# A change to a kernel

A Trainium2 kernel in raw Bass. Each change is traced through the code before it is run; then its result is given, and at the end why.

## The inputs

From the reference program:

~~~python
D_MODEL = 1024
BATCH = 1
SEQ = 256
DEPTH = 2
N_EVEN = (DEPTH + 1) // 2
N_ODD = DEPTH // 2
ROPE_THETA = 10000.0
NORM_EPS = 1e-6
MLA_HEADS = 8
MLA_Q_LORA = 384
MLA_KV_LORA = 256
MLA_NOPE = 64
MLA_ROPE = 32
MLA_V = 64
ATTN_Q_BLOCK = 128
MOBA_HEADS = 8
MOBA_HEAD_DIM = 64
MOBA_BLOCK = 256
MOBA_TOPK = 3
MOBA_Q_CHUNK = 32
MOBA_QKV = 3 * MOBA_HEADS * MOBA_HEAD_DIM
SPLIT_POINTS = (MLA_Q_LORA, MLA_Q_LORA + MLA_KV_LORA, MLA_Q_LORA + MLA_KV_LORA + MLA_ROPE)
D_IN_PROJ = MLA_Q_LORA + MLA_KV_LORA + MLA_ROPE + MOBA_QKV
D_MIX = MLA_HEADS * MLA_V + MOBA_HEADS * MOBA_HEAD_DIM
CONV_WIDTH = 31
PEER_HEADS = 8
PEER_N_KEYS = 128
PEER_N_EXPERTS = PEER_N_KEYS * PEER_N_KEYS
PEER_D_KEY = 256
PEER_D_HALF = PEER_D_KEY // 2
PEER_TOPK = 16
PEER_TOKEN_CHUNK = 128
kernel_name = "hybrid_mla_moba_conformer_peer"
~~~

The reference program's inputs, by name, type and shape:

~~~text
x: float32 [1, 256, 1024]
positions: int32 [1, 256]
norm_mix: float32 [2, 1024]
norm_ffn: float32 [2, 1024]
norm_final: float32 [1024]
attn_w_in: float32 [1, 1024, 2208]
mla_q_norm: float32 [1, 384]
mla_w_uq: float32 [1, 384, 768]
mla_kv_norm: float32 [1, 256]
mla_w_ukv: float32 [1, 256, 1024]
attn_w_out: float32 [1, 1024, 1024]
conv_w_in: float32 [1, 1024, 2048]
conv_b_in: float32 [1, 2048]
conv_w_dw: float32 [1, 31, 1024]
conv_b_dw: float32 [1, 1024]
conv_ln_g: float32 [1, 1024]
conv_ln_b: float32 [1, 1024]
conv_w_out: float32 [1, 1024, 1024]
conv_b_out: float32 [1, 1024]
peer_w_q: float32 [2, 1024, 2048]
peer_subkeys: float32 [2, 8, 2, 128, 128]
peer_u: float32 [2, 16384, 1024]
peer_v: float32 [2, 16384, 1024]
~~~

## The kernel

This version passes the check below. Parts that the changes do not touch are left out, as marked.

~~~python
from contextlib import ExitStack, contextmanager
import numpy as np
import concourse.bass as bass
from concourse import mybir
P = 128
SEQ, D = 256, 1024
TILES = SEQ // P
KD = D // P
LAYERS = 2
EPS = 1e-6
THETA = 10000.0
HEADS = 8
Q_LORA, KV_LORA, NOPE, ROPE, VD = 384, 256, 64, 32, 64
# ... lines 14 to 19 left out
D_IN = OFF_MQ + 3 * MOBA
NQ = HEADS * QK
TAPS = 31
KEYS, TOPK, HALF = 128, 16, 128
EXPERTS = KEYS * KEYS
RING = 8
NF = ROPE // 2 + HD // 2
PHASES = LAYERS * TILES
SLOTS = HEADS * TOPK
CHUNK = 512
PROJ_CHUNKS = [(n, min(CHUNK, D_IN - n)) for n in range(0, D_IN, CHUNK)]
ATTN_HEADS = 2 * HEADS
C_MIX = 0
C_BIN = C_MIX + LAYERS * KD
C_BDW = C_BIN + 2 * KD
C_LNG = C_BDW + KD
C_LNB = C_LNG + KD
C_QN = C_LNB + KD
C_KVN = C_QN + Q_LORA // P
C_TAPS = C_KVN + KV_LORA // P
# ... lines 40 to 43 left out
N_PROJ, N_NORM = 2 + len(PROJ_CHUNKS), 2
J_C, J_U, J_KV, J_QT, J_KT, J_MQT, J_MKT, J_HEAD = 0, 2, 4, 6, 8, 10, 11, 12
J_OT = J_HEAD + 3 * ATTN_HEADS
J_W = J_OT + 2
N_MIX = J_W + 2
J_GLU, J_ACC, J_Z, J_CW = 2, 2 + KD, 4 + KD, 6 + KD
N_CONV = J_CW + 2
PROJ_AT = [0, N_PROJ]
MIX_AT = [2 * N_PROJ, 2 * N_PROJ + N_MIX + N_NORM]
NORM_AT = [MIX_AT[0] + N_MIX, MIX_AT[1] + N_MIX]
CONV_AT = [NORM_AT[1] + N_NORM, NORM_AT[1] + 2 * N_NORM + N_CONV]
NORM_AT += [CONV_AT[0] + N_CONV, CONV_AT[1] + N_CONV]
BANKS = 3
def build(nc, x_in, pos_in, cols_in, const_in, mask_in, w_in, w_uq, w_ukv, w_out, c_in, c_out, c_bout,
# ... lines 58 to 61 left out
    with ctx:
        def sb(name, words, dt=f32):
            return ctx.enter_context(nc.sbuf_tensor(name, [P, words], dt))
        def sem(name):
            return ctx.enter_context(nc.semaphore(name))
# ... lines 67 to 69 left out
        iota16 = sb("iota16", TOPK)
        inv = sb("inv", NF)
# ... lines 72 to 92 stand in the diff
        arena = sb("arena", max(sum(size.values()), sum(conv_size.values())))
        at, part = 0, {}
# ... lines 95 to 118 left out
        cout = part["cout"].rearrange("p (k n) -> p k n", k=KD)
        cbias = part["cb"]
        uT = part["uT"].rearrange("p (c t) -> p c t", c=KD)
        acc = part["acc"].rearrange("p (c t) -> p c t", c=KD)
# ... lines 123 to 125 left out
        q_t, q_T, eq = qq[:, 0:2 * P], qq[:, 2 * P:4 * P], qq
        sc = sb("sc", 2 * KEYS)
# ... lines 128 to 153 left out
        qpsum = ctx.enter_context(nc.psum_tensor("qpsum", [P, CHUNK], f32))
        tpsum = ctx.enter_context(nc.psum_tensor("tpsum", [P, CHUNK], f32))
        spsum = ctx.enter_context(nc.psum_tensor("spsum", [P, CHUNK], f32))
        banks = [ctx.enter_context(nc.psum_tensor(f"bank{b}", [P, CHUNK], f32)) for b in range(BANKS)]
        consts_in = sem("consts_in")
        x_loaded = [sem(f"x_loaded{t}") for t in range(TILES)]
        win_in = [sem(f"win_in{n}") for n in range(len(PROJ_CHUNKS))]
        uq_in, ukv_in, wout_in = sem("uq_in"), sem("ukv_in"), sem("wout_in")
        wq_loaded, gain_in = sem("wq_loaded"), sem("gain_in")
        cin_in = [sem(f"cin_in{j}") for j in range(4)]
        cout_in = sem("cout_in")
        out_sent = sem("out_sent")
        bank_full = [sem(f"bank_full{b}") for b in range(BANKS)]
        bank_free = [sem(f"bank_free{b}") for b in range(BANKS)]
        dve_step, act_step = sem("dve_step"), sem("act_step")
        hn_ready, xn_ready = sem("hn_ready"), sem("xn_ready")
        cn_ready, rope_ready, qpe_ready = sem("cn_ready"), sem("rope_ready"), sem("qpe_ready")
        max_ready, o_ready, x_mixed = sem("max_ready"), sem("o_ready"), sem("x_mixed")
        sig_ready, acc_ready, z_ready, half_done = sem("sig_ready"), sem("acc_ready"), sem("z_ready"), sem("half_done")
        q_ready, q_copied, qT_ready, qT_copied = sem("q_ready"), sem("q_copied"), sem("qT_ready"), sem("qT_copied")
        s_ready, s_copied = sem("s_ready"), sem("s_copied")
        routed = [sem(f"routed{i}") for i in range(TOPK // RING)]
        best_ready, exp_ready, g_ready, g_taken = sem("best_ready"), sem("exp_ready"), sem("g_ready"), sem("g_taken")
        dot_ready, diag_ready, v_used = sem("dot_ready"), sem("diag_ready"), sem("v_used")
        ring_free, settled = sem("ring_free"), sem("settled")
        row_in = [sem(f"row_in{b}") for b in range(RING)]
        y_taken, final_ready, id_ready = sem("y_taken"), sem("final_ready"), sem("id_ready")
        def full(eng, j):
            eng.wait_ge(bank_full[j % BANKS], j // BANKS + 1)
        def emptied(eng, j):
            eng.wait_ge(bank_free[j % BANKS], j // BANKS + 1)
# ... lines 185 to 191 left out
        def settle(eng):
            eng.sem_inc(settled, 1)
        class Own:
            def __init__(self, eng, signal):
                self.eng, self.sem, self.n, self.turn = eng, signal, 0, 0
            def did(self, ins):
                ins.then_inc(self.sem, 1)
                self.n += 1
            def wait(self, back=0):
                self.eng.wait_ge(self.sem, self.turn + (self.n - back))
            def then(self, ins):
                self.did(ins)
                self.wait()
            @contextmanager
            def loop(self, i, times, per):
                start = self.n
                self.turn = i * per
# ... lines 209 to 214 stand in the diff
            sp.dma_start(xt(0), x_in[0:P, :]).then_inc(x_loaded[0], 16)
            for dst, src in ((ident[:, :], const_in[:, K_ID:K_ID + P]), (iota16[:, :], const_in[:, K_IOTA:K_IOTA + TOPK]),
                             (inv[:, :], const_in[:, K_INV:K_INV + NF]), (cols[:, :], cols_in[:, :]),
                             (eq[:, 0:SEQ], mask_in[:, :]), (posi[:, :], pos_in[:, :])):
                sp.dma_start(dst, src).then_inc(consts_in, 16)
            w_in_ = w_in.rearrange("(k p) n -> p k n", p=P)
            for c, (n, w) in enumerate(PROJ_CHUNKS):
                sp.dma_start(win_[c], w_in_[:, :, n:n + w]).then_inc(win_in[c], 16)
                if c == 0:
                    sp.dma_start(xt(1), x_in[P:SEQ, :]).then_inc(x_loaded[1], 16)
# ... lines 225 to 256 stand in the diff
                    for j in range(4):
# ... lines 258 to 270 stand in the diff
            sp.wait_ge(out_sent, 16 * TILES)
        @block.gpsimd
        def _(pool):
            pool.sem_inc(ring_free, RING)
            for p in range(PHASES):
                with pool.Fori(0, HEADS) as h:
                    for k in range(TOPK):
                        if k % RING == 0:
                            pool.wait_ge(routed[k // RING], h + (p * HEADS + 1))
# ... lines 280 to 282 left out
                        pool.indirect_dma_start(
                            out=ring[:, b * 2 * D:(b + 1) * 2 * D], out_offset=None, in_=table[:, :],
                            in_offset=bass.IndirectOffsetOnAxis(ap=idx[k // RING][:, b:b + 1], axis=0)).then_inc(row_in[b], 16)
        @block.tensor
        def _(pe):
# ... lines 288 to 294 left out
            def turn_over(j, src):
                for i in range(2):
                    transposes(j + i, [src[:, (4 * i + k) * P:(4 * i + k + 1) * P] for k in range(4)])
            def gemm(j, lhs, rhs, width):
                bank = bank_of(pe, j)
                for k, (l, r) in enumerate(zip(lhs, rhs)):
                    last = mm(bank[:, 0:width], l, r, k == 0, k == len(lhs) - 1)
                last.then_inc(bank_full[j % BANKS], 1)
# ... lines 303 to 312 left out
            def mix_products(t):
# ... lines 314 to 328 left out
                for i in range(2):
                    transposes(J + J_QT + i, [qsb[:, (4 * i + h) * QK:(4 * i + h + 1) * QK] for h in range(4)], QK)
                emptied(pe, J + J_KV)
                for i in range(2):
                    transposes(J + J_KT + i, [kfull[:, 4 * i + h, :] for h in range(4)], QK)
# ... lines 334 to 340 stand in the diff
                    j = J + 3 * a
                    bank = bank_of(pe, j)
# ... lines 343 to 347 left out
                        l, r = mqT[s:s + HD, b, :], mkT[s:s + HD, b, 0:W]
                    mm(bank[:, 0:W], l, r, False, True).then_inc(bank_full[j % BANKS], 1)
# ... lines 350 to 362 stand in the diff
            def mix_out(t):
                J = MIX_AT[t]
                pe.wait_ge(o_ready, t + 1)
                turn_over(J + J_OT, o)
                emptied(pe, J + J_OT)
                emptied(pe, J + J_OT + 1)
                pe.wait_ge(wout_in, 16)
# ... lines 370 to 382 stand in the diff
                    bank = bank_of(pe, j)
                    for g in range(2):
                        cs = g * 256 + (c % 2) * P
# ... lines 386 to 392 stand in the diff
                pe.wait_ge(z_ready, t + 1)
# ... lines 394 to 402 stand in the diff
                for k in range(KD):
                    last = mm(qpsum[:, 0:2 * HALF], xnT[:, k, :], wq_[:, k, :], k == 0, k == KD - 1)
                last.then_inc(q_ready, 1)
            def peer_qT(H):
                pe.wait_ge(q_copied, H + 1)
                held(pe, qT_copied, H)
                for c in range(2):
                    last = nc.tensor.transpose(tpsum[:, c * P:(c + 1) * P], q_t[:, c * HALF:(c + 1) * HALF], ident[:, :])
                last.then_inc(qT_ready, 1)
            def peer_scores(H):
                pe.wait_ge(qT_copied, H + 1)
                held(pe, s_copied, H)
                for c in range(2):
                    last = mm(spsum[:, c * KEYS:(c + 1) * KEYS], q_T[:, c * P:(c + 1) * P], skT[:, c * KEYS:(c + 1) * KEYS], True, True)
                last.then_inc(s_ready, 1)
            def peer_slot(H, k, stop=False):
                pe.wait_ge(diag_ready, H * TOPK + (k + 1))
                b = k % RING
                for half in range(2):
                    last = mm(ypsum[:, half * CHUNK:(half + 1) * CHUNK], diag[:, (k % 2) * P:(k % 2 + 1) * P],
                              ring[:, b * 2 * D + D + half * CHUNK:b * 2 * D + D + (half + 1) * CHUNK], False, stop,
                              skip_group_check=True)
# ... lines 425 to 468 stand in the diff
            def run(out_, in_, func=ACT.Copy, **kw):
                return nc.scalar.activation(out_, in_, func, **kw)
            def free(j, ins):
                ins.then_inc(bank_free[j % BANKS], 1)
            def take(j, out_, n=CHUNK, rows_=P, **kw):
                full(act, j)
                free(j, run(out_, banks[j % BANKS][0:rows_, 0:n], **kw))
            def take_scaled(j, dst, k0, count, col):
                full(act, j)
                for i in range(count):
                    last = run(dst[:, k0 + i, :], banks[j % BANKS][:, i * P:(i + 1) * P], scale=cols[:, col + i:col + i + 1])
                free(j, last)
# ... lines 481 to 486 left out
            def mix_products(t):
                J = MIX_AT[t]
                if t:
                    act.wait_ge(x_mixed, t)
# ... lines 491 to 499 left out
                def keys(j, dst, rows_):
                    full(act, j)
                    free(j, run(dst, banks[j % BANKS][0:rows_, :].rearrange("p (h t) -> p h t", h=4)))
                for i in range(2):
# ... lines 504 to 513 stand in the diff
                    free(J + 3 * a, run(pb[a % 2][:, 0:W], banks[(J + 3 * a) % BANKS][:, 0:W], ACT.Exp,
                                        bias=nmax[:, a % 2:a % 2 + 1], accum_out=rows[:, a:a + 1]))
            def mix_out(t):
# ... lines 517 to 536 stand in the diff
                for i in range(2):
                    j = J + J_Z + i
                    full(act, j)
                    for k in range(4):
                        c = 4 * i + k
                        last = run(hT_[:, c, :], banks[j % BANKS][:, k * P:(k + 1) * P], ACT.Silu,
                                   scale=cols[:, C_LNG + c:C_LNG + c + 1], bias=cols[:, C_LNB + c:C_LNB + c + 1])
                    free(j, last)
            def peer_copy(H, ready, copied, dst, psum, used):
                act.wait_ge(ready, H + 1)
                held(act, used, H)
                if dst is q_t:
                    held(act, routed[0], H)
                run(dst[:, :], psum[:, 0:2 * P]).then_inc(copied, 1)
            def peer_exp(H):
                act.wait_ge(best_ready, H + 1)
                run(e_g[:, :], best[:, :], ACT.Exp, bias=nbest[:, 0:1], accum_out=e_sum[:, 0:1]).then_inc(exp_ready, 1)
            def peer_gates(H):
                act.wait_ge(g_ready, H + 1)
                run(g_cur[:, :], g_next[:, :]).then_inc(g_taken, 1)
                act.wait_ge(g_taken, H + 1)
            def peer_slot(H, k, first=False):
                act.wait_ge(dot_ready, H * TOPK + (k + 1))
                own.then(run(gel[:, k:k + 1], dot[:, k:k + 1], ACT.Gelu))
                own.then(run(coef[:, k:k + 1], gel[:, k:k + 1], scale=g_cur[:, k:k + 1]))
                if not (first and k < 2):
                    act.wait_ge(ring_free, H * TOPK + (k - 1 + RING))
# ... lines 564 to 610 stand in the diff
            V = nc.vector
            def free(j, ins):
                ins.then_inc(bank_free[j % BANKS], 1)
# ... lines 614 to 626 left out
            def rms(src, n):
                mean_square(src, n, 0)
                power(small[:, 0:1], 1, small[:, 2:3], small[:, 4:5])
                return small[:, 2:3]
# ... lines 631 to 647 left out
            def mix_products(t):
# ... lines 649 to 664 left out
                dve.sem_inc(rope_ready, 1)
                for i in range(2):
# ... lines 667 to 673 stand in the diff
                    j = J + 3 * a
# ... lines 675 to 695 stand in the diff
                    full(dve, j)
                    xs = xt(t)[:, i * CHUNK:(i + 1) * CHUNK]
                    free(j, V.tensor_tensor(xs, xs, banks[j % BANKS][:, :], ALU.add))
# ... lines 699 to 732 stand in the diff
                J = CONV_AT[t]
                for i in range(2):
                    emptied(dve, J + J_ACC + i)
                    own.did(V.bn_stats(small[:, 0:6] if i == 0 else eqs, v[:, i * CHUNK:(i + 1) * CHUNK]))
                own.wait()
                own.then(V.bn_aggr(small[:, 12:14], small[:, 0:12]))
                own.then(V.tensor_scalar(small[:, 0:1], small[:, 13:14], EPS, None, ALU.add))
# ... lines 740 to 754 stand in the diff
                low = -3.0e38
                if part_ == 0:
                    dve.wait_ge(s_copied, H + 1)
# ... lines 758 to 760 left out
                    for c in range(2):
                        own.wait(1)
# ... lines 763 to 765 left out
                    own.wait()
# ... lines 767 to 803 left out
                if part_ in (5, 7):
                    i = (part_ - 5) // 2
                    V.scalar_tensor_tensor(out=idx[i][:, :], in0=sel[:, i * RING:(i + 1) * RING], scalar=float(KEYS),
                                           in1=sel[:, TOPK + i * RING:TOPK + (i + 1) * RING],
                                           op0=ALU.mult, op1=ALU.add).then_inc(routed[i], 1)
                if part_ == 6:
                    dve.wait_ge(exp_ready, H + 1)
                    own.then(V.reciprocal(e_inv[:, :], e_sum[:, :]))
# ... lines 812 to 852 stand in the diff
            V.tensor_copy(ident16[:, :], ident[:, :]).then_inc(id_ready, 1)
# ... lines 854 to 859 left out
            for t in range(TILES):
                for c in range(2):
                    own.did(V.tensor_scalar(ang[:, c * NF:(c + 1) * NF], inv[:, :], posf[:, t:t + 1], None, ALU.mult))
                own.wait()
                for c, quarter in ((0, 0.25), (1, 0.0)):
# ... lines 865 to 869 left out
                    if c == 0:
                        own.then(V.tensor_scalar(ang[:, s], ang[:, s], float(np.pi / 2), None, ALU.add))
                own.then(V.tensor_scalar(trig[:, t * 2 * NF:(t + 1) * 2 * NF], ang, 3.1415925, -3.1415925, ALU.min, ALU.max))
# ... lines 873 to 895 stand in the diff
    a = {k: np.asarray(v) for k, v in inputs.items()}
    def split(w):
        return np.ascontiguousarray(w.reshape(-1, P).T)
    taps = a["conv_w_dw"][0].reshape(TAPS, KD, P).transpose(2, 1, 0).reshape(P, KD * TAPS)
    cols = np.concatenate([split(a["norm_mix"]), split(a["conv_b_in"]), split(a["conv_b_dw"]), split(a["conv_ln_g"]),
# ... lines 901 to 924 left out
~~~

## The check

Each version is built for the chip and then run in the instruction-level simulator with its race detector on. The run must end, and the outputs must be finite and agree with the reference within bounds. A version can fail by a data race, a semaphore race, a deadlock, NaN or inf, wrong values, a read of memory that it has not written, or a refusal by the build. The simulator fills memory that was never written with NaN and refuses most reads of bytes that still belong to an earlier tile.

## Change 1, to the kernel above

~~~diff
--- before.py
+++ after.py
@@ -72,21 +72,21 @@
         cols = sb("cols", COLS)
         trig = sb("trig", TILES * 2 * NF)
         x = sb("x", TILES * D)
-        gain = sb("gain", D)
         hT = sb("hT", D)
-        xn = sb("xn", 2 * D)
+        xns = sb("xns", 3 * D)
         junk = sb("junk", D, bf16)
         wq = sb("wq", KD * 2 * HALF)
         skT = sb("skT", 2 * KEYS)
         ring = sb("ring", RING * 2 * D)
         def xt(t):
             return x[:, t * D:(t + 1) * D]
-        xn_ = xn[:, 0:D]
-        xnT = xn[:, D:2 * D].rearrange("p (k t) -> p k t", k=KD)
+        xn = [xns[:, 0:D], xns[:, 2 * D:3 * D]]
+        xnT_ = xns[:, D:2 * D]
+        xnT = xnT_.rearrange("p (k t) -> p k t", k=KD)
         hT_ = hT[:, :].rearrange("p (k t) -> p k t", k=KD)
         wq_ = wq[:, :].rearrange("p (k n) -> p k n", k=KD)
         win_ = [ring[:, n * KD:(n + w) * KD].rearrange("p (k n) -> p k n", k=KD) if w == CHUNK
-                else xn[:, 0:w * KD].rearrange("p (k n) -> p k n", k=KD) for n, w in PROJ_CHUNKS]
+                else xns[:, D:D + w * KD].rearrange("p (k n) -> p k n", k=KD) for n, w in PROJ_CHUNKS]
         size = dict(uq=3 * NQ, ukv=2 * D, wout=KD * D, proj=TILES * D_IN, vmla=TILES * MOBA, qT=HEADS * P,
                     mqT=HEADS // 2 * P, kT=HEADS * SEQ, mkT=HEADS // 2 * SEQ, pp=4 * SEQ, o=D, sums=2 * ATTN_HEADS)
         conv_size = dict(cin=KD * 2 * D, cout=KD * CHUNK, cb=CHUNK, uT=KD * (TAPS - 1 + SEQ), acc=D, v=D)
@@ -209,6 +209,12 @@
                 yield
                 assert self.n - start == per, self.n - start
                 self.turn, self.n = 0, start + per * times
+        def load_conv_out(eng, n):
+            if n:
+                eng.wait_ge(half_done, n)
+            cs = (n % 2) * CHUNK
+            eng.dma_start(cout, c_out.rearrange("(k p) n -> p k n", p=P)[:, :, cs:cs + CHUNK]).then_inc(cout_in, 16)
+            eng.dma_start(cbias, c_bout[0:1, cs:cs + CHUNK].to_broadcast([P, CHUNK])).then_inc(cout_in, 16)
         block = ctx.enter_context(nc.Block())
         @block.sync
         def _(sp):
@@ -225,32 +231,27 @@
             sp.dma_start(uq, w_uq.rearrange("(k p) n -> p k n", p=P)).then_inc(uq_in, 16)
             sp.dma_start(ukv, w_ukv.rearrange("(k p) n -> p k n", p=P)).then_inc(ukv_in, 16)
             sp.dma_start(wout, w_out.rearrange("(k p) n -> p k n", p=P)).then_inc(wout_in, 16)
-            def load_gain(n):
-                sp.dma_start(gain[:, :], gains_in[n:n + 1, :].to_broadcast([P, D])).then_inc(gain_in, 16)
+            def load_gain(p):
+                n = min(p // TILES, LAYERS)
+                sp.dma_start(xn[p % 2], gains_in[n:n + 1, :].to_broadcast([P, D])).then_inc(gain_in, 16)
             def load_head(layer, h):
                 sp.dma_start(wq_, wq_in[layer].rearrange("(k p) n -> p k n", p=P)[:, :, bass.ds(h * 2 * HALF, 2 * HALF)])\
                   .then_inc(wq_loaded, 16)
                 sp.dma_start(skT[:, :], sk_in[layer][:, bass.ds(h * 2 * KEYS, 2 * KEYS)]).then_inc(wq_loaded, 16)
-            def load_conv_out(n):
-                if n:
-                    sp.wait_ge(half_done, n)
-                cs = (n % 2) * CHUNK
-                sp.dma_start(cout, c_out.rearrange("(k p) n -> p k n", p=P)[:, :, cs:cs + CHUNK]).then_inc(cout_in, 16)
-                sp.dma_start(cbias, c_bout[0:1, cs:cs + CHUNK].to_broadcast([P, CHUNK])).then_inc(cout_in, 16)
             load_gain(0)
+            load_head(0, 0)
             for p in range(PHASES):
-                layer = p // TILES
                 if p == 0:
-                    load_head(0, 0)
+                    sp.wait_ge(x_mixed, 1)
                 else:
-                    sp.wait_ge(s_ready, p * HEADS)
-                    load_head(layer, 0)
-                if p == TILES:
-                    sp.wait_ge(xn_ready, TILES)
-                    load_gain(1)
+                    sp.wait_ge(y_taken, p)
+                load_gain(p + 1)
                 with sp.Fori(1, HEADS) as h:
                     sp.wait_ge(s_ready, h + p * HEADS)
-                    load_head(layer, h)
+                    load_head(p // TILES, h)
+                if p + 1 < PHASES:
+                    sp.wait_ge(s_ready, (p + 1) * HEADS)
+                    load_head((p + 1) // TILES, 0)
                 if p == 0:
                     sp.wait_ge(x_mixed, TILES)
                     cw = c_in.rearrange("(k p) n -> p k n", p=P)
@@ -258,13 +259,7 @@
                         for g in range(2):
                             sp.dma_start(cin[:, j, :, g * 256:(g + 1) * 256], cw[:, :, g * D + j * 256:g * D + (j + 1) * 256])\
                               .then_inc(cin_in[j], 16)
-                    load_conv_out(0)
-                if p in (1, 2):
-                    for n in (2 * p - 1, 2 * p):
-                        if n < 4:
-                            load_conv_out(n)
-            sp.wait_ge(xn_ready, PHASES)
-            load_gain(2)
+                    load_conv_out(sp, 0)
             for t in range(TILES):
                 sp.wait_ge(final_ready, t + 1)
                 sp.dma_start(out[t * P:(t + 1) * P, :], xt(t)).then_inc(out_sent, 16)
@@ -334,7 +329,7 @@
                 pe.wait_ge(rope_ready, t + 1)
                 transposes(J + J_MQT, [proj[t][:, OFF_MQ + i * P:OFF_MQ + (i + 1) * P] for i in range(4)])
                 transposes(J + J_MKT, [proj[t][:, OFF_MK + i * P:OFF_MK + (i + 1) * P] for i in range(4)])
-            def mix_heads(t):
+            def mix_heads(t, a0, a1):
                 J = MIX_AT[t] + J_HEAD
                 W = (t + 1) * P
                 def scores(a):
@@ -350,13 +345,14 @@
                 def values(a, s):
                     return vmla[s][:, a * VD:(a + 1) * VD] if a < HEADS else \
                         proj[s][:, OFF_MV + (a - HEADS) * HD:OFF_MV + (a - HEADS + 1) * HD]
-                for i in range(MIX_AT[t] + J_QT, MIX_AT[t] + J_HEAD):
-                    emptied(pe, i)
-                scores(0)
-                for a in range(ATTN_HEADS):
+                if a0 == 0:
+                    for i in range(MIX_AT[t] + J_QT, MIX_AT[t] + J_HEAD):
+                        emptied(pe, i)
+                scores(a0)
+                for a in range(a0, a1):
                     emptied(pe, J + 3 * a)
                     transposes(J + 3 * a + 1, [pb[a % 2][:, s * P:(s + 1) * P] for s in range(t + 1)])
-                    if a + 1 < ATTN_HEADS:
+                    if a + 1 < a1:
                         scores(a + 1)
                     emptied(pe, J + 3 * a + 1)
                     gemm(J + 3 * a + 2, [pT[a % 2][:, s, :] for s in range(t + 1)], [values(a, s) for s in range(t + 1)], VD)
@@ -370,13 +366,14 @@
                 for i in range(2):
                     gemm(J + J_W + i, [hT_[:, k, :] for k in range(KD)],
                          [wout[:, k, i * CHUNK:(i + 1) * CHUNK] for k in range(KD)], CHUNK)
-            def conv_glu(t):
+            def conv_glu(t, c0, c1):
                 J = CONV_AT[t]
-                pe.wait_ge(hn_ready, TILES + t + 1)
-                turn_over(J, v)
-                emptied(pe, J)
-                emptied(pe, J + 1)
-                for c in range(KD):
+                if c0 == 0:
+                    pe.wait_ge(hn_ready, TILES + t + 1)
+                    turn_over(J, v)
+                    emptied(pe, J)
+                    emptied(pe, J + 1)
+                for c in range(c0, c1):
                     if t == 0 and c % 2 == 0:
                         pe.wait_ge(cin_in[c // 2], 32)
                     j = J + J_GLU + c
@@ -386,7 +383,7 @@
                         for k in range(KD):
                             last = mm(bank[:, g * P:(g + 1) * P], cin[:, c // 2, k, cs:cs + P], hT_[:, k, :], k == 0, k == KD - 1)
                     last.then_inc(bank_full[j % BANKS], 1)
-            def conv_out(t):
+            def conv_norm(t):
                 J = CONV_AT[t]
                 pe.wait_ge(acc_ready, t + 1)
                 turn_over(J + J_ACC, part["acc"])
@@ -394,9 +391,9 @@
                 turn_over(J + J_Z, v)
                 emptied(pe, J + J_Z)
                 emptied(pe, J + J_Z + 1)
-                for i in range(2):
-                    pe.wait_ge(cout_in, 32 * (2 * t + i + 1))
-                    gemm(J + J_CW + i, [hT_[:, k, :] for k in range(KD)], [cout[:, k, :] for k in range(KD)], CHUNK)
+            def conv_out(t, i):
+                pe.wait_ge(cout_in, 32 * (2 * t + i + 1))
+                gemm(CONV_AT[t] + J_CW + i, [hT_[:, k, :] for k in range(KD)], [cout[:, k, :] for k in range(KD)], CHUNK)
             def peer_q(H):
                 pe.wait_ge(wq_loaded, (H + 1) * 32)
                 held(pe, q_copied, H)
@@ -425,44 +422,70 @@
                 last.then_inc(ring_free, 1)
             def peer_start(p):
                 pe.wait_ge(xn_ready, p + 1)
-                turn_over(NORM_AT[p], xn_)
+                turn_over(NORM_AT[p], xn[p % 2])
                 emptied(pe, NORM_AT[p])
                 emptied(pe, NORM_AT[p] + 1)
+            def peer_seed(p):
                 if p:
                     pe.wait_ge(y_taken, p)
                 for half in range(2):
                     mm(ypsum[:, half * CHUNK:(half + 1) * CHUNK], ident[:, :],
                        xt(p % TILES)[:, half * CHUNK:(half + 1) * CHUNK], True, False, skip_group_check=True)
-                peer_q(p * HEADS)
-                peer_qT(p * HEADS)
-                peer_scores(p * HEADS)
-            def peer(p):
-                with pe.Fori(0, HEADS - 1) as h:
-                    for k in range(TOPK):
-                        peer_slot(h + p * HEADS, k)
-                        if k == 1:
-                            peer_q(h + (p * HEADS + 1))
-                        if k == 3:
-                            peer_qT(h + (p * HEADS + 1))
-                        if k == 5:
-                            peer_scores(h + (p * HEADS + 1))
+            def peer_head(H, N, stop=False):
                 for k in range(TOPK):
-                    peer_slot((p + 1) * HEADS - 1, k, stop=k == TOPK - 1)
+                    peer_slot(H, k, stop=stop and k == TOPK - 1)
+                    if N is not None and k == 1:
+                        peer_q(N)
+                    if N is not None and k == 3:
+                        peer_qT(N)
+                    if N is not None and k == 5:
+                        peer_scores(N)
+            def heads(p, h0, h1):
+                with pe.Fori(h0, h1) as h:
+                    peer_head(h + p * HEADS, h + (p * HEADS + 1))
+            def last_head(p):
+                N = (p + 1) * HEADS
+                peer_head(N - 1, N if p + 1 < PHASES else None, stop=True)
+                if p + 1 < PHASES:
+                    peer_seed(p + 1)
             pe.wait_ge(consts_in, 6 * 16)
             pe.wait_ge(id_ready, 1)
             project(0)
             project(1)
-            for t in range(TILES):
-                mix_products(t)
-                mix_heads(t)
-                mix_out(t)
-                peer_start(t)
-                peer(t)
-            for t in range(TILES):
-                conv_glu(t)
-                conv_out(t)
-                peer_start(TILES + t)
-                peer(TILES + t)
+            mix_products(0)
+            mix_heads(0, 0, ATTN_HEADS)
+            mix_out(0)
+            peer_start(0)
+            peer_seed(0)
+            peer_q(0)
+            peer_qT(0)
+            peer_scores(0)
+            heads(0, 0, 1)
+            mix_products(1)
+            heads(0, 1, 2)
+            mix_heads(1, 0, 8)
+            heads(0, 2, 4)
+            mix_heads(1, 8, 16)
+            heads(0, 4, 5)
+            mix_out(1)
+            heads(0, 5, 7)
+            peer_start(1)
+            last_head(0)
+            for p in (1, 2):
+                heads(p, 0, 1)
+                conv_glu(p - 1, 0, 4)
+                heads(p, 1, 2)
+                conv_glu(p - 1, 4, 8)
+                heads(p, 2, 5)
+                conv_norm(p - 1)
+                conv_out(p - 1, 0)
+                heads(p, 5, 6)
+                conv_out(p - 1, 1)
+                heads(p, 6, 7)
+                peer_start(p + 1)
+                last_head(p)
+            heads(3, 0, 7)
+            last_head(3)
         @block.scalar
         def _(act):
             own = Own(act, act_step)
@@ -504,10 +527,10 @@
                     keys(J + J_KT + i, kT[0:QK, 4 * i:4 * i + 4, t * P:(t + 1) * P], QK)
                 take(J + J_MQT, mqT[:, :, :].rearrange("p h t -> p (h t)"), scale=HD ** -0.5)
                 keys(J + J_MKT, mkT[:, :, t * P:(t + 1) * P], P)
-            def mix_heads(t):
+            def mix_heads(t, a0, a1):
                 J = MIX_AT[t] + J_HEAD
                 W = (t + 1) * P
-                for a in range(ATTN_HEADS):
+                for a in range(a0, a1):
                     act.wait_ge(max_ready, t * ATTN_HEADS + a + 1)
                     if a >= 2:
                         emptied(act, J + 3 * (a - 2) + 1)
@@ -517,20 +540,21 @@
                 J = MIX_AT[t] + J_OT
                 for i in range(2):
                     take(J + i, hT[:, i * CHUNK:(i + 1) * CHUNK])
-            def conv_glu(t):
+            def conv_glu(t, c0, c1):
                 J = CONV_AT[t]
-                if t:
+                if t and c0 == 0:
                     act.wait_ge(half_done, 2 * t)
-                for i in range(2):
-                    take_scaled(J + i, hT_, 4 * i, 4, C_MIX + KD + 4 * i)
-                for c in range(KD):
+                if c0 == 0:
+                    for i in range(2):
+                        take_scaled(J + i, hT_, 4 * i, 4, C_MIX + KD + 4 * i)
+                for c in range(c0, c1):
                     j = J + J_GLU + c
                     full(act, j)
                     if c >= 2:
                         emptied(act, j - 2)
                     run(sig[c % 2], banks[j % BANKS][:, P:2 * P], ACT.Sigmoid,
                         bias=cols[:, C_BIN + KD + c:C_BIN + KD + c + 1]).then_inc(sig_ready, 1)
-            def conv_out(t):
+            def conv_norm(t):
                 J = CONV_AT[t]
                 for i in range(2):
                     take(J + J_ACC + i, v[:, i * CHUNK:(i + 1) * CHUNK])
@@ -564,47 +588,66 @@
                 run(diag[:, (k % 2) * P:(k % 2 + 1) * P], ident[:, :], scale=coef[:, k:k + 1]).then_inc(diag_ready, 1)
             def peer_start(p):
                 for i in range(2):
-                    take(NORM_AT[p] + i, xn[:, D + i * CHUNK:D + (i + 1) * CHUNK])
-                H = p * HEADS
-                peer_copy(H, q_ready, q_copied, q_t, qpsum, qT_ready)
-                peer_copy(H, qT_ready, qT_copied, q_T, tpsum, s_ready)
-                peer_copy(H, s_ready, s_copied, sc, spsum, routed[0])
-                peer_exp(H)
-            def peer(p):
-                with act.Fori(0, HEADS - 1) as h:
-                    H, N = h + p * HEADS, h + (p * HEADS + 1)
-                    with own.loop(h, HEADS - 1, 2 * TOPK):
-                        peer_gates(H)
-                        for k in range(TOPK):
-                            peer_slot(H, k)
-                            if k == 1:
-                                peer_copy(N, q_ready, q_copied, q_t, qpsum, qT_ready)
-                            if k == 3:
-                                peer_copy(N, qT_ready, qT_copied, q_T, tpsum, s_ready)
-                            if k == 5:
-                                peer_copy(N, s_ready, s_copied, sc, spsum, routed[0])
-                            if k == 9:
-                                peer_exp(N)
-                H = (p + 1) * HEADS - 1
+                    take(NORM_AT[p] + i, xnT_[:, i * CHUNK:(i + 1) * CHUNK])
+            def peer_head(H, N):
                 peer_gates(H)
                 for k in range(TOPK):
                     peer_slot(H, k)
+                    if N is not None and k == 1:
+                        peer_copy(N, q_ready, q_copied, q_t, qpsum, qT_ready)
+                    if N is not None and k == 3:
+                        peer_copy(N, qT_ready, qT_copied, q_T, tpsum, s_ready)
+                    if N is not None and k == 5:
+                        peer_copy(N, s_ready, s_copied, sc, spsum, routed[0])
+                    if N is not None and k == 9:
+                        peer_exp(N)
+            def heads(p, h0, h1):
+                with act.Fori(h0, h1) as h:
+                    with own.loop(h - h0, h1 - h0, 2 * TOPK):
+                        peer_head(h + p * HEADS, h + (p * HEADS + 1))
+            def last_head(p):
+                N = (p + 1) * HEADS
+                peer_head(N - 1, N if p + 1 < PHASES else None)
             act.wait_ge(consts_in, 6 * 16)
             act.wait_ge(id_ready, 2)
             run(trig[:, :], trig[:, :], ACT.Sin).then_inc(id_ready, 1)
             project(0)
             project(1)
-            for t in range(TILES):
-                mix_products(t)
-                mix_heads(t)
-                mix_out(t)
-                peer_start(t)
-                peer(t)
-            for t in range(TILES):
-                conv_glu(t)
-                conv_out(t)
-                peer_start(TILES + t)
-                peer(TILES + t)
+            mix_products(0)
+            mix_heads(0, 0, ATTN_HEADS)
+            mix_out(0)
+            peer_start(0)
+            peer_copy(0, q_ready, q_copied, q_t, qpsum, qT_ready)
+            peer_copy(0, qT_ready, qT_copied, q_T, tpsum, s_ready)
+            peer_copy(0, s_ready, s_copied, sc, spsum, routed[0])
+            peer_exp(0)
+            heads(0, 0, 1)
+            mix_products(1)
+            heads(0, 1, 2)
+            mix_heads(1, 0, 8)
+            heads(0, 2, 4)
+            mix_heads(1, 8, 16)
+            heads(0, 4, 5)
+            mix_out(1)
+            heads(0, 5, 7)
+            peer_start(1)
+            last_head(0)
+            for p in (1, 2):
+                heads(p, 0, 1)
+                conv_glu(p - 1, 0, 4)
+                heads(p, 1, 2)
+                conv_glu(p - 1, 4, 8)
+                heads(p, 2, 5)
+                conv_norm(p - 1)
+                load_conv_out(act, 2 * p - 1)
+                heads(p, 5, 6)
+                if p == 1:
+                    load_conv_out(act, 2)
+                heads(p, 6, 7)
+                peer_start(p + 1)
+                last_head(p)
+            heads(3, 0, 7)
+            last_head(3)
         @block.vector
         def _(dve):
             own = Own(dve, dve_step)
@@ -667,7 +710,7 @@
                     emptied(dve, J + J_U + i)
                 rotate(qsb.rearrange("p (h d) -> p h d", h=HEADS)[:, :, NOPE:QK], HEADS, ROPE // 2, t, 0)
                 dve.sem_inc(qpe_ready, 1)
-            def mix_heads(t):
+            def mix_heads(t, a0, a1):
                 J = MIX_AT[t] + J_HEAD
                 W = (t + 1) * P
                 def maximum(a):
@@ -675,21 +718,22 @@
                     full(dve, j)
                     V.tensor_reduce(nmax[:, a % 2:a % 2 + 1], banks[j % BANKS][:, 0:W], AX.X, ALU.max, negate=True)\
                      .then_inc(max_ready, 1)
-                maximum(0)
-                for a in range(ATTN_HEADS):
+                maximum(a0)
+                for a in range(a0, a1):
                     j = J + 3 * a + 1
                     full(dve, j)
                     if a == 0:
                         emptied(dve, MIX_AT[t] + J_KT + 1)
                     free(j, V.tensor_copy(pT[a % 2][:, 0:t + 1, :].rearrange("p s t -> p (s t)"), banks[j % BANKS][:, 0:W]))
-                    if a + 1 < ATTN_HEADS:
+                    if a + 1 < a1:
                         maximum(a + 1)
                     own.then(V.reciprocal(rinv[:, a:a + 1], rows[:, a:a + 1]))
                     full(dve, j + 1)
                     ins = V.tensor_scalar(o[:, a * VD:(a + 1) * VD], banks[(j + 1) % BANKS][:, 0:VD], rinv[:, a:a + 1], None, ALU.mult)
                     free(j + 1, ins)
-                emptied(dve, J + 3 * (ATTN_HEADS - 1) + 2)
-                dve.sem_inc(o_ready, 1)
+                if a1 == ATTN_HEADS:
+                    emptied(dve, J + 3 * (ATTN_HEADS - 1) + 2)
+                    dve.sem_inc(o_ready, 1)
             def mix_out(t):
                 for i in range(2):
                     j = MIX_AT[t] + J_W + i
@@ -699,34 +743,33 @@
                 for i in range(2):
                     emptied(dve, MIX_AT[t] + J_W + i)
                 dve.sem_inc(x_mixed, 1)
-            def conv_glu(t):
+            def conv_glu(t, c0, c1):
                 J = CONV_AT[t]
-                r = rms(xt(t), D)
-                if t:
-                    dve.wait_ge(half_done, 2 * t)
-                V.tensor_scalar(v, xt(t), r, None, ALU.mult).then_inc(hn_ready, 1)
-                if t == 0:
-                    own.did(V.memset(uT[:, :, 0:TAPS - 1], 0.0))
-                for c in range(KD):
+                if c0 == 0:
+                    r = rms(xt(t), D)
+                    V.tensor_scalar(v, xt(t), r, None, ALU.mult).then_inc(hn_ready, 1)
+                    if t == 0:
+                        own.did(V.memset(uT[:, :, 0:TAPS - 1], 0.0))
+                for c in range(c0, c1):
                     j = J + J_GLU + c
                     dve.wait_ge(sig_ready, t * KD + c + 1)
                     full(dve, j)
                     free(j, V.scalar_tensor_tensor(out=uT[:, c, TAPS - 1 + t * P:TAPS - 1 + (t + 1) * P],
                                                    in0=banks[j % BANKS][:, 0:P], scalar=cols[:, C_BIN + c:C_BIN + c + 1],
                                                    in1=sig[c % 2], op0=ALU.add, op1=ALU.mult))
-            def conv_taps(t):
+            def first_tap(t):
                 for c in range(KD):
                     emptied(dve, CONV_AT[t] + J_GLU + c)
                 for c in range(KD):
                     own.did(V.tensor_scalar(acc[:, c, :], uT[:, c, t * P:(t + 1) * P], cols[:, C_TAPS + c * TAPS:C_TAPS + c * TAPS + 1],
                                             cols[:, C_BDW + c:C_BDW + c + 1], ALU.mult, ALU.add))
-                with dve.Fori(1, TAPS) as k:
-                    with own.loop(k - 1, TAPS - 1, KD):
-                        for c in range(KD):
-                            own.wait(KD - 1)
-                            own.did(V.scalar_tensor_tensor(
-                                out=acc[:, c, :], in0=uT[:, c, bass.ds(k + t * P, P)],
-                                scalar=cols[:, bass.ds(k + (C_TAPS + c * TAPS), 1)], in1=acc[:, c, :], op0=ALU.mult, op1=ALU.add))
+            def tap(t, k):
+                for c in range(KD):
+                    own.wait(KD - 1)
+                    own.did(V.scalar_tensor_tensor(
+                        out=acc[:, c, :], in0=uT[:, c, bass.ds(k + t * P, P)],
+                        scalar=cols[:, bass.ds(k + (C_TAPS + c * TAPS), 1)], in1=acc[:, c, :], op0=ALU.mult, op1=ALU.add))
+            def taps_done():
                 own.wait()
                 dve.sem_inc(acc_ready, 1)
             def conv_norm(t):
@@ -740,15 +783,14 @@
                 power(small[:, 0:1], 1, small[:, 2:3], small[:, 4:5])
                 V.tensor_scalar(v, v, small[:, 12:13], small[:, 2:3], ALU.subtract, ALU.mult).then_inc(z_ready, 1)
             eqs = small[:, 6:12]
-            def conv_out(t):
-                for i in range(2):
-                    j = CONV_AT[t] + J_CW + i
-                    full(dve, j)
-                    xs = xt(t)[:, i * CHUNK:(i + 1) * CHUNK]
-                    free(j, V.tensor_tensor(xs, xs, banks[j % BANKS][:, :], ALU.add))
-                    emptied(dve, j)
-                    V.tensor_tensor(xs, xs, cbias, ALU.add).then_inc(half_done, 1)
-                    dve.wait_ge(half_done, 2 * t + i + 1)
+            def conv_out(t, i):
+                j = CONV_AT[t] + J_CW + i
+                full(dve, j)
+                xs = xt(t)[:, i * CHUNK:(i + 1) * CHUNK]
+                free(j, V.tensor_tensor(xs, xs, banks[j % BANKS][:, :], ALU.add))
+                emptied(dve, j)
+                V.tensor_tensor(xs, xs, cbias, ALU.add).then_inc(half_done, 1)
+                dve.wait_ge(half_done, 2 * t + i + 1)
             def route(H, layer, part_):
                 top_, topi_, topf_ = (r[:, :].rearrange("p (c k) -> p c k", c=2) for r in (top, topi, topf))
                 sc_, sc2_ = (r[:, :].rearrange("p (c k) -> p c k", c=2) for r in (sc, sc2))
@@ -812,41 +854,45 @@
                     held(dve, g_taken, H)
                     V.tensor_scalar(g_next[:, :], e_g[:, :], e_inv[:, :], None, ALU.mult).then_inc(g_ready, 1)
             OWN_PER_ROUTE = 6 + 6 + 4 + 4 + 3 + 1
-            def dots(H, k):
+            def dots(p, H, k):
                 b = k % RING
                 dve.wait_ge(row_in[b], H * 32 + 16 * (k // RING + 1))
-                V.tensor_tensor_reduce(out=junk[:, :], in0=xn_, in1=ring[:, b * 2 * D:b * 2 * D + D], scale=1.0, scalar=0.0,
+                V.tensor_tensor_reduce(out=junk[:, :], in0=xn[p % 2], in1=ring[:, b * 2 * D:b * 2 * D + D], scale=1.0, scalar=0.0,
                                        op0=ALU.mult, op1=ALU.add, accum_out=dot[:, k:k + 1]).then_inc(dot_ready, 1)
                 dve.wait_ge(dot_ready, H * TOPK + (k + 1))
             def peer_start(p):
                 r = rms(xt(p % TILES), D)
-                dve.wait_ge(gain_in, 16 * (p // TILES + 1))
-                if p:
-                    dve.wait_ge(s_ready, p * HEADS)
-                V.scalar_tensor_tensor(out=xn_, in0=xt(p % TILES), scalar=r, in1=gain[:, :], op0=ALU.mult, op1=ALU.mult)\
+                dve.wait_ge(gain_in, 16 * (p + 1))
+                V.scalar_tensor_tensor(out=xn[p % 2], in0=xt(p % TILES), scalar=r, in1=xn[p % 2], op0=ALU.mult, op1=ALU.mult)\
                  .then_inc(xn_ready, 1)
                 dve.wait_ge(xn_ready, p + 1)
-                for part_ in range(8):
-                    route(p * HEADS, p // TILES, part_)
-            def peer(p):
-                layer = p // TILES
-                with dve.Fori(0, HEADS - 1) as h:
-                    with own.loop(h, HEADS - 1, OWN_PER_ROUTE):
-                        for k in range(TOPK):
-                            dots(h + p * HEADS, k)
-                            if 6 <= k < 13:
-                                route(h + (p * HEADS + 1), layer, k - 6)
-                        route(h + (p * HEADS + 1), layer, 7)
+            TAP_SLOTS = [0, 1, 2, 3, 4, 5, 12, 13, 14, 15]
+            def peer_head(p, H, N, layer, first_of=None):
                 for k in range(TOPK):
-                    dots((p + 1) * HEADS - 1, k)
+                    dots(p, H, k)
+                    if N is not None and 6 <= k < 13:
+                        route(N, layer, k - 6)
+                    if first_of is not None and k in TAP_SLOTS:
+                        tap(p - 1, first_of + TAP_SLOTS.index(k))
+                if N is not None:
+                    route(N, layer, 7)
+            def heads(p, h0, h1, taps=False):
+                per = OWN_PER_ROUTE + (KD * len(TAP_SLOTS) if taps else 0)
+                with dve.Fori(h0, h1) as h:
+                    with own.loop(h - h0, h1 - h0, per):
+                        peer_head(p, h + p * HEADS, h + (p * HEADS + 1), p // TILES, (h - h0) * len(TAP_SLOTS) + 1 if taps else None)
             def peer_end(p):
                 dve.wait_ge(ring_free, RING + (p + 1) * SLOTS)
                 V.tensor_copy(xt(p % TILES), ypsum[:, :]).then_inc(y_taken, 1)
                 dve.wait_ge(y_taken, p + 1)
+            def last_head(p):
+                N = (p + 1) * HEADS
+                peer_head(p, N - 1, N if p + 1 < PHASES else None, (p + 1) // TILES)
+                peer_end(p)
             def final(t):
                 r = rms(xt(t), D)
-                dve.wait_ge(gain_in, 16 * 3)
-                V.scalar_tensor_tensor(out=xt(t), in0=xt(t), scalar=r, in1=gain[:, :], op0=ALU.mult, op1=ALU.mult)\
+                dve.wait_ge(gain_in, 16 * (PHASES + 1))
+                V.scalar_tensor_tensor(out=xt(t), in0=xt(t), scalar=r, in1=xn[PHASES % 2], op0=ALU.mult, op1=ALU.mult)\
                  .then_inc(final_ready, 1)
             dve.wait_ge(consts_in, 6 * 16)
             own.did(V.tensor_copy(mask16[:, :], eq[:, 0:SEQ]))
@@ -873,23 +919,43 @@
             dve.sem_inc(id_ready, 1)
             project(0)
             project(1)
-            for t in range(TILES):
-                mix_products(t)
-                mix_heads(t)
-                mix_out(t)
-                peer_start(t)
-                peer(t)
-                peer_end(t)
-            for t in range(TILES):
-                conv_glu(t)
-                conv_taps(t)
-                conv_norm(t)
-                conv_out(t)
-                peer_start(TILES + t)
-                peer(TILES + t)
-                peer_end(TILES + t)
-            for t in range(TILES):
-                final(t)
+            mix_products(0)
+            mix_heads(0, 0, ATTN_HEADS)
+            mix_out(0)
+            peer_start(0)
+            for part_ in range(8):
+                route(0, 0, part_)
+            heads(0, 0, 1)
+            mix_products(1)
+            heads(0, 1, 2)
+            mix_heads(1, 0, 8)
+            heads(0, 2, 4)
+            mix_heads(1, 8, 16)
+            heads(0, 4, 5)
+            mix_out(1)
+            heads(0, 5, 7)
+            peer_start(1)
+            last_head(0)
+            for p in (1, 2):
+                heads(p, 0, 1)
+                conv_glu(p - 1, 0, 4)
+                heads(p, 1, 2)
+                conv_glu(p - 1, 4, 8)
+                first_tap(p - 1)
+                heads(p, 2, 5, taps=True)
+                taps_done()
+                conv_norm(p - 1)
+                conv_out(p - 1, 0)
+                heads(p, 5, 6)
+                conv_out(p - 1, 1)
+                heads(p, 6, 7)
+                peer_start(p + 1)
+                last_head(p)
+            heads(3, 0, 5)
+            final(0)
+            heads(3, 5, 7)
+            last_head(3)
+            final(1)
 def kernel(**inputs):
     import concourse.bacc as bacc
     from concourse.bass_utils import run_bass_kernel_spmd
~~~

### Trace

1. The diff in order.
 - SBUF: `gain` goes; `xn` (2D) becomes `xns` (3D) with `xn[0]`, `xnT_`, `xn[1]`; the last `win_` chunk moves to `xns[:, D:...]`.
 - `load_conv_out` takes an engine argument.
 - SP: `load_gain(p)` writes `xn[p % 2]`; its waits become `x_mixed` and `y_taken`; the next phase's head is loaded early.
 - PE: `mix_heads`, `conv_glu` and `conv_out` are split; `peer_seed`, `heads` and `last_head` interleave with peer.
 - ACT: the same split, and `load_conv_out` for 1 to 3 on its queue.
 - DVE: the same split, taps inside heads, `half_done` wait removed from `conv_glu`, `gain_in` thresholds `16 * (p + 1)`, `final(0)` moved earlier.

2. Space and aliasing. D + 2D words become 3D, so the total does not change. D_IN = 384+256+32+1536 = 2208, so the last chunk has w = 160 and takes 1280 words: words 1024 to 2303 of `xns`. That covers `xnT_` and the first 256 words of `xn[1]`. Does a gain load hit it? `load_gain(0)` writes words 0 to 1023, disjoint. `load_gain(1)` writes `xn[1]` after `sp.wait_ge(x_mixed, 1)`, which DVE raises after both of PE's projections and `mix_out(0)`. ACT writes `xnT_` later still. Closed.

3. Bank order. PE uses indices PROJ, MIX0, NORM0, MIX1, NORM1, CONV0, NORM2, CONV1, NORM3. `MIX_AT[1]` adds `N_MIX + N_NORM`, and `CONV_AT[1]` adds `2 * N_NORM + N_CONV`, which is the new issue order. Splitting at a = 8 has `scores(8)` use J+24 after J+23, and ACT and DVE split at the same place.

4. `own` counters. ACT does 2 per slot, 32 per head, matching `2 * TOPK`. DVE does 24 per route, plus 8*10 = 80 with taps. `heads(p, 2, 5, taps=True)` gives k = (h-2)*10+1+index: 1..10, 11..20, 21..30, which are the 30 taps after the first. `own.wait(KD - 1)` covers the same channel's prior write; route operations between only push that write further back. Holds for first, middle and last trips.

5. Gain thresholds and buffers.
 - p=0 loads gain 1 into `xn[1]`; p=1 loads gain 2 into `xn[0]` after `y_taken` 1, when phase 0's dots are over.
 - p=2 loads into `xn[1]` after `y_taken` 2. p=3 loads row min(2,2)=2 into `xn[0]` after `y_taken` 3, and `final` waits for 80 and reads `xn[0]`.
 Layer rows are 0,0,1,1,2. Values agree.

6. Are the increments of `gain_in` themselves ordered with the waits? For p >= 1, DVE passes `gain_in >= 16*(p+1)` in `peer_start(p)`, then runs `last_head(p-1)`, whose `peer_end` raises `y_taken` to p. SP issues `load_gain(p+1)` only after that, so no later increment can meet the earlier threshold.

7. p = 0 differs. SP issues `load_gain(0)` near the start and waits for nothing on `gain_in`. After `load_head(0, 0)` it executes `sp.wait_ge(x_mixed, 1)` and `load_gain(1)`; both gain loads carry `.then_inc(gain_in, 16)`. DVE raises `x_mixed` at the end of `mix_out(0)`, and only afterwards runs `rms` and `dve.wait_ge(gain_in, 16)`. So when the second DMA may be issued, no printed line has shown the first complete. Partial completions of the two can add up to 16, and so can the second alone.

8. Does the shared SP queue close this? The Trainium skill's DMA page says completion is not FIFO per issuing engine, and that two in-flight DMAs sharing a semaphore can let a wait pass before the earlier one has fully landed. Sixteen engines finish independently, so queue order does not show here that gain 0 has landed when the wait for 16 passes. Could `x_mixed` imply gain 0 has landed? Its producers use x, weights and constants, with their own semaphores. The old code issued gain 1 only after `xn_ready` reached 2, behind the DVE wait for 16; that ordering has gone with the removed wait. If the wait passes early, DVE's read of `xn[0]` is also unordered with the DMA write of gain 0.

9. Other DMA semaphores.
 - `wq_loaded`: the load for head 8 follows `s_ready` 8, behind PE's 8*32 wait.
 - `cout_in`: load 1 follows `half_done` 1, behind PE's 32 wait; loads 2 and 3 likewise, although issued from ACT.
 Both are ordered, unlike gain 0 and gain 1.

10. `conv_glu` without `half_done`. For t=1 DVE itself waited `half_done` 2 at the end of `conv_out(0, 1)`, and PE had read `v` before that product. ACT's `hT_` keeps its `half_done` wait. Closed.

11. `ypsum` and `xnT`. `peer_seed(p + 1)` waits `y_taken` p+1, and DVE copies `ypsum` before raising it. ACT rewrites `xnT_` after `bank_full` of NORM, which PE raises after its last `peer_q` of the phase; MATMULs complete in program order. For deadlock, SP loads head 8 after `s_ready` 8, before needing `y_taken` 1, so PE's `peer_q(8)` is fed. ACT's `half_done` 1 wait needs DVE `conv_out(0,0)`, which needs only finished work.

12. Mix scratch and `sig` beside the running peer: those allocation lines are left out, so nothing is claimed.

13. Ranking. Indices, counters, banks and progress trace through. The one unclosed place is `gain_in`: threshold 16 can be met by increments of two unordered DMAs, on the first phase, whatever the actual timing. That points to a semaphore race, with the gain 0 write against the DVE read as its companion. The remaining doubt is whether the detector treats one queue's DMAs as ordered; on actual timing gain 0 should land long before and the values would be right. The forecast is a semaphore race.

Verdict before the run: it fails with a semaphore race (chance of passing: 30 in 100).

### Result

The version failed with a semaphore race.

~~~text
SemaphoreRace: DVE (I-7393) waits for semaphore $112 gain_in >= 16, which can be met by SP (I-68) (incremented it to 16) and also by SP (I-72) (incremented it to 32): on hardware the wait may pass after either.
~~~

## Trying a fix

Steps 7 and 8 found this fault. SP (I-68) is likely `load_gain(0)` and SP (I-72) `load_gain(1)`; `x_mixed` does not show that the first has landed, so either can meet the DVE's `gain_in >= 16`. The second load needs `xn_ready` 1, which follows that wait.

~~~diff
--- before.py
+++ after.py
@@ -243,5 +243,5 @@
             for p in range(PHASES):
                 if p == 0:
-                    sp.wait_ge(x_mixed, 1)
+                    sp.wait_ge(xn_ready, 1)
                 else:
                     sp.wait_ge(y_taken, p)
~~~

The DVE raises `xn_ready` to 1 only after its `gain_in` wait for 16, so the second load's increments come after that wait. It also follows `mix_out(0)`, so the reuse of the last projection chunk's words stays covered. No cycle appears: the first gain load and head 0 are issued beforehand, and the second gain is needed only in `peer_start(1)`. No count or space changes. The main risk is another fault in the interleaved phases or left-out aliases that this message hid. Chance of passing: 77 in 100.

The patched version passed the check.

The run confirms that waiting for `xn_ready` 1 before `load_gain(1)` removes the race, and no other fault showed; the patched version was not run on a chip. It cures the fault, since gain 0 has landed before gain 1 is issued. It gives up overlapping that load with `rms` and the scaling in `peer_start(0)`. SP could instead keep the wait for `x_mixed` 1 and add a wait for `gain_in` 16 beside it; the second load's increments would then come after the ones that the DVE's wait counts. That the last projection chunk's words are free rests partly on left-out lines of `project`.

## Why change 1 failed

The deciding rule is in the Trainium skill's DMA page: completions are not FIFO per issuing engine, and two DMAs in flight on one semaphore can fill one threshold. On a DMA semaphore like this one, an increment that a wait did not count is safe only when it is ordered after the wait or after the increments counted.

Before the change, `sp.wait_ge(xn_ready, TILES)` before `load_gain(1)` supplied the first of these. A chip could read `xn[0]` before gain 0 landed; the early issue makes that unlikely.

The trace in hindsight. The forecast of the first run was right, and steps 7 and 8 decided it. Recounts hold: 160 * 8 = 1280 words, 24 own steps per route plus 80 for taps, taps 1 to 30, gain rows 0, 0, 1, 1, 2. The result settles the doubt in step 13 for such a wait: the checker does not take the shared queue alone as ordering two DMAs' increments of one semaphore. The companion named there, the gain 0 write against the DVE read of `xn[0]`, was not reported, and the patched version orders the two. Step 12 left the mix scratch and `sig` open because their lines are not printed; the pass found no fault there in the simulator.

To carry over. When a prefetch into a second buffer is moved earlier and both loads increment one DMA semaphore, check that the second is issued either after the consumer's wait for the first load or after the first load's full count has been waited for, for instance by the issuing engine. Issue order on the same queue supplies neither, so use one semaphore per in-flight buffer or keep such a wait.
